# A change to a kernel

A Trainium2 kernel in raw Bass. Each change is traced through the code before it is run; then its result is given, and at the end why.

## The inputs

From the reference program:

~~~python
D_MODEL = 2048
BATCH = 1
SEQ = 256
DEPTH = 1
DEC_BATCH = 8
DEC_SEQ = 4
PAST_LEN = 2048
PAGE_SIZE = 128
N_MEM = 256
D_MIX = D_MODEL
D_A = D_MIX // 4
D_B = D_MIX // 4
D_C = D_MIX // 2
CONV_A_WIDTH = 31
S5_GROUP = 16
S5_GROUPS = D_B // S5_GROUP
S5_STATE = 64
SSD_HEAD_DIM = 64
SSD_HEADS = D_C // SSD_HEAD_DIM
SSD_GROUPS = 2
SSD_HPG = SSD_HEADS // SSD_GROUPS
SSD_STATE = 128
SSD_CONV_WIDTH = 4
SSD_CHUNK = 128
D_XBC = D_C + 2 * SSD_GROUPS * SSD_STATE
D_IN = 2 * D_A + D_B + D_C + D_XBC + SSD_HEADS
IN_SPLITS = (D_A, 2 * D_A, 2 * D_A + D_B, 2 * D_A + D_B + D_C, 2 * D_A + D_B + D_C + D_XBC)
XA_HEADS = 4
XA_HEAD_DIM = D_MODEL // XA_HEADS
D_FF = 5504
FFN_CONV_WIDTH = 3
EPS = 1e-6
kernel_name = "hymba_style_conv_s5_ssd_hybrid_step"
~~~

The reference program's inputs, by name, type and shape:

~~~text
x_prompt: float32 [1, 256, 2048]
x_sample: float32 [8, 4, 2048]
mem_prompt: float32 [1, 256, 2048]
cache_mem_k: float32 [1, 8, 256, 4, 512]
cache_mem_v: float32 [1, 8, 256, 4, 512]
state_conv_a: float32 [1, 8, 30, 512]
state_s5_re: float32 [1, 8, 32, 64]
state_s5_im: float32 [1, 8, 32, 64]
state_conv_c: float32 [1, 8, 3, 1536]
state_ssd: float32 [1, 8, 16, 64, 128]
state_ffn_conv: float32 [1, 8, 2, 5504]
norm_mix_w: float32 [1, 2048]
w_in: float32 [1, 2048, 4112]
conv_a_w: float32 [1, 31, 512]
conv_a_b: float32 [1, 512]
ln_a_w: float32 [1, 512]
ln_a_b: float32 [1, 512]
s5_lam_re: float32 [1, 32, 64]
s5_lam_im: float32 [1, 32, 64]
s5_log_dt: float32 [1, 32]
s5_b_re: float32 [1, 32, 64, 16]
s5_b_im: float32 [1, 32, 64, 16]
s5_c_re: float32 [1, 32, 16, 64]
s5_c_im: float32 [1, 32, 16, 64]
s5_d: float32 [1, 512]
s5_glu_w: float32 [1, 512, 512]
s5_glu_b: float32 [1, 512]
conv_c_w: float32 [1, 4, 1536]
conv_c_b: float32 [1, 1536]
ssd_dt_bias: float32 [1, 16]
ssd_a_log: float32 [1, 16]
ssd_d: float32 [1, 16]
ssd_norm_w: float32 [1, 1024]
w_out: float32 [1, 2048, 2048]
norm_xa_w: float32 [1, 2048]
norm_mem_w: float32 [1, 2048]
xa_wq: float32 [1, 2048, 2048]
xa_wk: float32 [1, 2048, 2048]
xa_wv: float32 [1, 2048, 2048]
xa_wo: float32 [1, 2048, 2048]
norm_ffn_w: float32 [1, 2048]
ffn_w_gate: float32 [1, 2048, 5504]
ffn_w_up: float32 [1, 2048, 5504]
ffn_conv_w: float32 [1, 3, 5504]
ffn_conv_b: float32 [1, 5504]
ffn_w_down: float32 [1, 5504, 2048]
final_norm_w: float32 [2048]
~~~

## The kernel

This version passes the check below. Parts that the changes do not touch are left out, as marked.

~~~python
import math
from contextlib import ExitStack
import concourse.bass as bass
from concourse import mybir
F32 = mybir.dt.float32
F32R = mybir.dt.float32r
ALU = mybir.AluOpType
ACT = mybir.ActivationFunctionType
AX = mybir.AxisListType
P = 128
D = 2048
KT = D // P
NP, NB, NL = 256, 8, 4
NS = NB * NL
T = NP + NS
# ... lines 16 to 28 left out
NH, HP, NST = 16, 64, 128
YT = NH * HP // P
XH, XD = 4, 512
# ... lines 32 to 43 left out
SERIES = {
# ... lines 45 to 51 left out
    "dve_mixers": (("centred", 4), ("conf_read", 1), ("conf_scaled", 4), ("cat_a", 4), ("tok_read", 3),
# ... lines 53 to 60 left out
    before = 0
# ... lines 62 to 75 left out
def hymba_step(nc, I, O):
    ctx = ExitStack()
    sems = {}
    def S(name):
        name = PLACE.get(name, (name, 0))[0]
        if name not in sems:
            sems[name] = ctx.enter_context(nc.semaphore(name))
        return sems[name]
    def at(name, count):
        return S(name), count + PLACE.get(name, (name, 0))[1]
    def alloc(stack, name, shape, dt=F32):
        return stack.enter_context(nc.sbuf_tensor(name, shape, dt))
    with ctx:
        def sb(name, shape, dt=F32):
            return alloc(ctx, name, shape, dt)
        ident = sb("ident", [P, P])
        ones = sb("ones", [P, P])
# ... lines 93 to 98 stand in the diff
        segmask = sb("segmask", [NH, T])
        prm = sb("prm", [P, 120 + 104 + 124])
        lev = ExitStack()
        mlo = alloc(lev, "mlo", [P, KT, NM], F32R)
        lev.close()
        xT = sb("xT", [P, KT, T])
        x_spill = nc.dram_tensor("x_spill", [P, KT, T], F32, kind="Internal").ap()
        ssq = sb("ssq", [P, T])
        sqt = sb("sqt", [P, T])
        rstd = sb("rstd", [P, T])
        hbuf = sb("hbuf", [P, 2, T])
        lev = ExitStack()
        raw_lo = alloc(lev, "raw_lo", [P, 4, 1024], F32R)
        lev.close()
        raw = sb("raw", [P, 4, 1024])
        msum = sb("msum", [P, 6])
        xsum = sb("xsum", [P, 2, 3])
        pairs = sb("pairs", [P, 2])
        gcol_b = sb("gcol_b", [P, 4])
# ... lines 118 to 123 left out
        lev = ExitStack()
# ... lines 125 to 130 left out
        lev = ExitStack()
# ... lines 132 to 134 left out
        hhi = sb("hhi", [P, KT, T], F32R)
        hlo = sb("hlo", [P, KT, T], F32R)
        lev = ExitStack()
        xtok = alloc(lev, "xtok", [P, 3, D])
        lev.close()
        lev = ExitStack()
# ... lines 141 to 143 left out
        lev = ExitStack()
# ... lines 145 to 147 left out
        kT = sb("kT", [P, KT, NM])
        vtok = sb("vtok", [P, MT, D])
# ... lines 150 to 153 left out
        lev = ExitStack()
        hT = alloc(lev, "hT", [P, KT, T])
        lev.close()
        lev = ExitStack()
# ... lines 158 to 162 left out
        xc = alloc(mixers, "xc", [P, 12, T])
        wdt = alloc(mixers, "wdt", [P, KT, NH])
        dtr = alloc(mixers, "dtr", [NH, 3, T])
        tokT = alloc(mixers, "tokT", [P, 9, NH])
        diag = alloc(mixers, "diag", [NH, NH])
        hcol = alloc(mixers, "hcol", [NH, 4])
        R_DT, R_CS, R_END = [dtr[:, i, :] for i in range(3)]
        R_RAW, R_EXP, R_LN, R_W, R_T = [zs[0:NH, i, :] for i in (3, 4, 5, 6, 7)]
        lev = ExitStack()
        rows = alloc(lev, "rows", [P, 3, P])
# ... lines 173 to 180 left out
        lev = ExitStack()
# ... lines 182 to 198 left out
        lev = ExitStack()
        xdt = alloc(lev, "xdt", [P, 3, NH * HP])
        xds = alloc(lev, "xds", [P, NH * HP])
        btok = alloc(lev, "btok", [P, 3, 2, NST])
        cb = alloc(lev, "cb", [P, 2, 2, P])
        cbs = alloc(lev, "cbs", [NS, 2, NS])
        pvT = alloc(lev, "pvT", [P, NH * HP])
        ecl = alloc(lev, "ecl", [P, NH])
        dec = alloc(lev, "dec", [P, 2, NP])
        decs = alloc(lev, "decs", [NS, 2, NS])
        eb = alloc(lev, "eb", [P, P + NS])
# ... lines 210 to 216 stand in the diff
        qm = alloc(lev, "qm", [P, KT, NB, NS])
        lev.close()
        whi = sb("whi", [P, 2, 1024], F32R)
        wlo = sb("wlo", [P, 2, 1024], F32R)
        lev = ExitStack()
        over = ExitStack()
        osum = alloc(over, "osum", [P, XD])
        over.close()
# ... lines 225 to 235 left out
        lev = ExitStack()
# ... lines 237 to 241 left out
        lev = ExitStack()
# ... lines 243 to 253 left out
        lev = ExitStack()
# ... lines 255 to 265 left out
        def turned_p(t):
            flat = pTm[:, t, :, :].rearrange("p b x -> p (b x)")
            first = flat[:, 0:7 * (P + NL)].rearrange("p (b x) -> p b x", x=P + NL)[:, :, 0:P]
            src = B[6 + t][:, 0:P].rearrange("p (h b l) -> p b h l", h=XH, b=NB)
            return ((first.rearrange("p b (h c) -> p b h c", c=NS)[:, :, :, 0:NL], src[:, 0:7]),
                    (pTm[:, t, 7, :].rearrange("p (h c) -> p h c", c=NS)[:, :, NS - NL:NS], src[:, 7]))
        B = [ctx.enter_context(nc.psum_tensor(f"bank{i}", [P, 512], F32)) for i in range(8)]
        def v3(ap, n):
            return ap.rearrange("p (a b) -> p a b", b=n)
        def vsplit(ap, n):
            return ap.rearrange("p (a b) -> p a b", a=n)
        def up_sample(t):
            return v3(up[:, t, UP:UP + NB * US], US)
        def xb(t):
            return xbr_a[:, t, :] if t < 7 else xbr_b[:, t - 7, :]
        def xbr_sample(t):
            return v3(xb(t)[:, XP:XP + NB * XS], XS)
# ... lines 283 to 290 left out
        DG = 8
# ... lines 292 to 342 left out
        def _(sp):
# ... lines 344 to 346 left out
            def first_states():
# ... lines 348 to 350 left out
                def hist_load(dst, src):
                    sp.dma_start(dst, src).then_inc(S("hist_loaded"), 16)
# ... lines 353 to 448 left out
            for half in range(2):
                c0 = half * DG * P
                def down(f, j):
                    sp.wait_ge(*at("w_lo", NB_DOWN + half * FT + f - 3))
                    slot = (NB_DOWN + half * FT + j) % 4
                    src = wd[f, :, c0:c0 + DG * P] if isinstance(f, int) \
                        else wd[bass.ds(f, 1), :, c0:c0 + DG * P].rearrange("a p n -> p (a n)")
                    sp.dma_start(raw[:, slot, :], src).then_inc(S(f"raw_loaded{slot}"), 16)
# ... lines 457 to 462 left out
            for n in range(4):
                for t in range(3):
# ... lines 465 to 469 left out
                    dst = O["y_prompt"][0, t * P:(t + 1) * P, n * 512:(n + 1) * 512] if t < 2 \
                        else O["y_sample"].rearrange("b l d -> (b l) d")[:, n * 512:(n + 1) * 512]
                    sp.dma_start(dst, yst[0:w, 3 * (n % 2) + t, :]).then_inc(S(f"st_y{n % 2}"), 16)
# ... lines 473 to 475 left out
        def _(pool):
            me = Own(pool, S("pool_step"))
            me.step(pool.memset(ident[:, :], 0.0))
# ... lines 479 to 481 left out
            me.step(pool.memset(bmask[:, :], 1.0))
# ... lines 483 to 485 left out
            me.step(pool.affine_select(out=ident[:, :], in_=ident[:, :], compare_op=ALU.not_equal, fill=1.0,
# ... lines 487 to 489 left out
            vneg = v3(negs[:, :], NL)
# ... lines 491 to 509 left out
                    me.link(pool.tensor_tensor(sqt[:, :], xT[:, k, :], xT[:, k, :], ALU.mult))
                    q = pool.tensor_tensor(ssq[:, :], ssq[:, :], sqt[:, :], ALU.add)
                    if k == tiles - 1:
                        q.then_inc(S("ssq_done"), 1)
                    else:
                        me.link(q)
            for h in range(XH):
                rows_h = bmask[NS * h:NS * (h + 1), :]
                me.link(pool.affine_select(out=rows_h, in_=rows_h, compare_op=ALU.is_ge, fill=0.0,
# ... lines 519 to 524 stand in the diff
                if j >= 1:
                    pool.wait_ge(*at("s5_h", 2 * j))
                pool.tensor_tensor(hAB[:, 0, :, :], g_, tabC[:, j, :].unsqueeze(1).to_broadcast([P, 2, NP]),
                                   ALU.mult).then_inc(S("s5_prod"), 1)
                pool.tensor_tensor(hAB[:, 1, :, :], g_, tabS[:, j, :].unsqueeze(1).to_broadcast([P, 2, NP]),
                                   ALU.mult).then_inc(S("s5_prod"), 1)
            pool.wait_ge(*at("s5_hs", 1))
            for i in range(2):
                last = hsr[:, i, :, :].rearrange("p j (b l) -> p b j l", l=NL)[:, :, :, NL - 1]
                pool.tensor_copy(s0s[:, i, :].rearrange("p (b j) -> p b j", j=SJ), last).then_inc(S("s5_fin"), 1)
            me.link(pool.memset(sqt[:, :], 0.0))
            for j in range(YT):
                g = j // 4
                for h in range(2):
                    pool.wait_ge(*at("decay", 4 * j + 2 * h + 1))
                    pool.tensor_tensor(vsplit(dec[:, h, :], 2), vsplit(dec[:, h, :], 2),
                                       cb[:, :, g, :], ALU.mult).then_inc(S("mixed"), 1)
                    pool.wait_ge(*at("decay", 4 * j + 2 * h + 2))
                    pool.tensor_tensor(decs[:, h, :], decs[:, h, :], cbs[:, g, :], ALU.mult)\
                        .then_inc(S("mixed"), 1)
# ... lines 545 to 547 left out
                pool.tensor_tensor(s0[:, j % 2, :, :], s0[:, j % 2, :, :],
                                   last.unsqueeze(2).to_broadcast([P, NB, NST]), ALU.mult)\
                    .then_inc(S("s0_decayed"), 1)
            for j in range(YT):
                pool.wait_ge(*at("gated", j + 1))
                dst = ssq if j < 4 else sqt
                me.link(pool.tensor_tensor(hbuf[:, 1, :], zs[:, j, :], zs[:, j, :], ALU.mult))
                q = pool.tensor_tensor(dst[:, :], dst[:, :], hbuf[:, 1, :], ALU.add)
# ... lines 556 to 585 left out
        def _(pe):
            def mm(out, l, r, start=True, stop=True):
                return pe.matmul(out, lhsT=l, rhs=r, start=start, stop=stop)
            pe.wait_ge(*at("consts", 1))
            pe.wait_ge(*at("x_loaded", 48))
            for k in range(KT):
                bk = B[4 + k % 3]
                if k >= 3:
                    pe.wait_ge(*at("s0_turned", k - 2))
                for t in range(2):
                    pe.transpose(bk[:, t * P:(t + 1) * P], xtok[:, t, k * P:(k + 1) * P], ident[:, :])
                if k == KT - 1:
                    pe.wait_ge(*at("mix_loaded", 16))
                    pe.transpose(B[0][:, 0:KT], rows[0:KT, 0, :], ident[0:KT, 0:KT])
                pe.transpose(bk[:, NP:T], xtok[0:NS, 2, k * P:(k + 1) * P], ident[0:NS, 0:NS]).then_inc(S("s0_t"), 1)
            pe.wait_ge(*at("norm_r", 2))
            for t in range(3):
                w = P if t < 2 else NS
                q = mm(B[7][:, t * P:t * P + w], xsum[0:w, 1, t:t + 1].to_broadcast([w, P]), ident[0:w, 0:w])
            q.then_inc(S("sum_mm"), 1)
            def in_group(g, hook):
                for s in range(8):
# ... lines 608 to 610 left out
                    for m in range(GM):
                        if s == 0 and g > 0:
                            pe.wait_ge(*at("in_read", 4 * (g - 1) + m + 1))
                        for kk in range(2):
                            if g == 0 and m == 0:
                                pe.wait_ge(*at("hmix", 2 * s + kk + 1))
                            q = mm(B[m][:, 0:T], w[:, kk, m * P:(m + 1) * P], hT[:, 2 * s + kk, :],
# ... lines 618 to 626 left out
            def s5_in(j):
# ... lines 628 to 631 left out
                for i in range(2):
                    l, r = s5_lhs(i, j)
                    q = pe.matmul(B[4 + j % 2][:, i * NP:(i + 1) * NP], lhsT=l, rhs=uT[r:r + 32, j // 4, 0:NP],
                                  start=True, stop=True, tile_position=(r, 0))
                q.then_inc(S("s5_in"), 1)
            def s5_out(j):
                jt, r = j // 4, 32 * (j % 4)
                bk = B[6 + jt % 2]
# ... lines 640 to 644 left out
                for i in range(2):
                    pe.wait_ge(*at("s5_h", 2 * j + i + 1))
                    q = pe.matmul(bk[r:r + 32, 0:NP], lhsT=cT[:, i, jt, r:r + 32], rhs=hri[:, j % 2, i, :],
                                  start=i == 0, stop=i == 1, tile_position=(0, r))
                q.then_inc(S("s5_h_used"), 1)
                for i in range(2):
                    q = pe.matmul(bk[r:r + 32, NP:T], lhsT=cT[:, i, jt, r:r + 32], rhs=hsr[:, i, j, :],
                                  start=i == 0, stop=i == 1, tile_position=(0, r))
                if j % 4 == 3:
                    q.then_inc(S("s5_y"), 1)
            def conf_sum(name, src, bk):
                for t in range(4):
                    pe.wait_ge(*at(name, t + 1))
                    q = mm(B[bk][:, 0:T], ones[:, :], src[:, t, :], t == 0, t == 3)
                q.then_inc(S("conf_mm"), 1)
            def export(r):
# ... lines 661 to 665 left out
                if r == 4:
                    pe.wait_ge(*at("s5_fin", 2))
                    for i in range(2):
                        pe.transpose(B[4][0:SJ, i * P:(i + 1) * P], fin[:, i, :], ident[:, :])
                    for i in range(2):
                        q = pe.transpose(B[5][:, i * P:(i + 1) * P], s0s[:, i, :], ident[:, :])
                else:
                    for t in range(4):
                        if r == 0:
                            pe.transpose(B[4][0:HA, t * P:(t + 1) * P], up[:, t, UP - HA:UP], ident[:, :])
                        else:
                            pe.transpose(B[4][0:HC, t * P:(t + 1) * P], xb(4 * (r - 1) + t)[:, XP - HC:XP],
                                         ident[:, :])
                    for t in range(4):
                        if r == 0:
                            q = pe.transpose(B[5][0:NS, t * P:(t + 1) * P], new_a[:, t * NS:(t + 1) * NS],
                                             ident[:, :])
                        else:
                            c0 = (4 * (r - 1) + t) * NB * HC
                            q = pe.transpose(B[5][0:NB * HC, t * P:(t + 1) * P], new_c[:, c0:c0 + NB * HC],
                                             ident[:, :])
                q.then_inc(S("ex_mm"), 1)
            def glu(m):
                if m == 0:
                    pe.wait_ge(*at("glu_loaded", 16))
                bk = B[4 + m % 2]
                if m >= 2:
                    pe.wait_ge(*at("s5_gate", m - 1))
                for k in range(4):
                    if m == 0:
                        pe.wait_ge(*at("s5_gelu", k + 1))
                    q = mm(bk[:, 0:T], glu_w[:, k, m * P:(m + 1) * P], uT[:, k, :], k == 0, k == 3)
                q.then_inc(S("glu_mm"), 1)
            def hook_in(x):
                if x == 1:
                    pe.wait_ge(*at("rows_loaded", 16 * 17))
                    pe.wait_ge(*at("rows_spread", 2))
                    pe.transpose(B[6][:, 0:120], rows[0:120, 0, :], ident[0:120, 0:120])
                    pe.transpose(B[6][:, 120:224], rows[0:104, 1, :], ident[0:104, 0:104])
                    pe.transpose(B[6][:, 224:348], rows[0:124, 2, :], ident[0:124, 0:124]).then_inc(S("s0_t"), 1)
                    pe.wait_ge(*at("wdt_loaded", 16))
                    for k in range(KT):
                        pe.wait_ge(*at("hmix", k + 1))
                        q = mm(B[7][0:NH, 0:T], wdt[:, k, :], hT[:, k, :], k == 0, k == KT - 1)
                    q.then_inc(S("dt_mm"), 1)
                if x == 2:
                    pe.wait_ge(*at("s0_turned", 17))
                    pe.wait_ge(*at("hist_loaded", 16 * 9))
                    for i in range(2):
                        q = pe.transpose(B[4][:, i * P:(i + 1) * P], srow[:, i, :], ident[:, :])
                    q.then_inc(S("s0_t"), 1)
                    for c in range(2):
                        for t in range(4):
                            q = pe.transpose(B[5 + c][:, t * 120:(t + 1) * 120], harow[:, c, t * P:(t + 1) * P],
                                             ident[0:120, 0:120])
                        q.then_inc(S("s0_t"), 1)
                if x == 4:
                    pe.wait_ge(*at("s0_turned", 18))
                    for t in range(12):
                        q = pe.transpose(B[4][:, t * 24:(t + 1) * 24], hcrow[:, t * P:(t + 1) * P],
                                         ident[0:24, 0:24])
                    q.then_inc(S("s0_t"), 1)
                if x == 7:
# ... lines 729 to 731 left out
                    for i in range(4):
                        for t in range(4):
                            src = bpad[:, i, 4 * t:4 * t + 4, :].rearrange("p a b -> p (a b)") if i < 2 \
                                else cpad[:, i - 2, t, :, :].rearrange("p a b -> p (a b)")
                            q = pe.transpose(B[4 + i][:, t * P:(t + 1) * P], src, ident[:, :])
                        q.then_inc(S("s0_t"), 1)
                if x == 10:
                    pe.wait_ge(*at("s0_turned", 25))
                    pe.wait_ge(*at("in_read", 4))
                    for r in range(4):
                        for i in range(2):
                            for jt in range(4):
                                l, row = s5_lhs(i, 4 * jt + r)
                                c0 = (4 * i + jt) * NS
                                q = pe.matmul(B[4 + r][:, c0:c0 + NS], lhsT=l, rhs=uT[row:row + 32, jt, NP:T],
                                              start=True, stop=True, tile_position=(row, 0))
# ... lines 748 to 766 left out
            def turn_mem(pair):
                if pair == 0:
                    pe.wait_ge(*at("memn", 2))
                    pe.wait_ge(*at("ex_read", 10))
                elif pair == 2:
                    pe.wait_ge(*at("conf_read", 1))
                elif pair >= 4:
                    pe.wait_ge(*at("m_lo", 2 * (pair - 1)))
                for k in (2 * pair, 2 * pair + 1):
                    for t in range(MT):
                        q = pe.transpose(mem_bank(pair)[:, (k % 2) * NM + t * P:(k % 2) * NM + (t + 1) * P],
                                         mtok[:, t, k * P:(k + 1) * P], ident[:, :])
# ... lines 779 to 796 stand in the diff
                    if c == 0:
                        pe.wait_ge(*at("in_read", 32))
# ... lines 799 to 811 stand in the diff
                    for g in range(2):
                        mm(B[6][:, (2 * c + g) * P:(2 * c + g + 1) * P], xc[:, 8 + g, c * P:(c + 1) * P],
                           xc[:, 10 + g, c * P:(c + 1) * P])
                for g in range(2):
                    q = mm(B[7][0:NS, g * NS:(g + 1) * NS], xc[:, 8 + g, NP:T], xc[:, 10 + g, NP:T])
                q.then_inc(S("cb_mm"), 1)
            def chunk_state(c):
                pe.wait_ge(*at("xds", c + 1))
                pe.wait_ge(*at("btok", 3))
                if c == 0:
                    pe.wait_ge(*at("xdt", 6))
                else:
                    pe.wait_ge(*at("st_read", 2))
                for g in range(2):
                    q = mm(B[2 + g][:, :], btok[:, c, g, :], xds[:, g * 512:(g + 1) * 512])
                q.then_inc(S("st_mm"), 1)
            def final_state():
                pe.wait_ge(*at("st_read", 4))
                for j in range(YT):
                    q = pe.transpose(B[2 + j // 4][:, (j % 4) * P:(j % 4 + 1) * P], xds[:, j * P:(j + 1) * P], ident[:, :])
                q.then_inc(S("st_mm"), 1)
            def kv_group(g, hook):
                for s in range(8):
# ... lines 835 to 838 left out
                    for t in range(MT):
# ... lines 840 to 843 left out
                        for kk in range(2):
# ... lines 845 to 848 left out
                            mm(B[t][:, :], xh, wh[:, kk, :], k == 0, False)
                            mm(B[t][:, :], xh, wl[:, kk, :], False, False)
                            q = mm(B[t][:, :], xl, wh[:, kk, :], False, k == KT - 1)
# ... lines 852 to 856 left out
            def k_turn(g):
                for i in range(2):
# ... lines 859 to 861 left out
                    for d in range(2):
                        for t in range(MT):
                            c0 = g * GW + (2 * i + d) * P
                            q = pe.transpose(B[6 + i][:, d * NM + t * P:d * NM + (t + 1) * P],
                                             vtok[:, t, c0:c0 + P], ident[:, :])
                    q.then_inc(S("k_t"), 1)
            def head_bcast(h, n=P):
                return ident[0:NH, h:h + 1].to_broadcast([NH, n])
            def ssd_a(j):
                for h in range(2):
# ... lines 872 to 875 left out
                    mm(B[2 + h][:, 0:T], head_bcast(2 * j + h), R_CS).then_inc(S("abc"), 1)
                if j > 0:
                    pe.wait_ge(*at("yo_read", j))
                else:
                    pe.wait_ge(*at("tok_read", 3))
                for h in range(2):
                    q = pe.matmul(B[4][HP * h:HP * (h + 1), 0:P + NS], lhsT=head_bcast(2 * j + h, HP),
                                  rhs=R_CS[:, P:T], start=True, stop=True, tile_position=(0, HP * h))
                q.then_inc(S("ebc"), 1)
                pe.wait_ge(*at(f"s0_loaded{j % 2}", 16 * (j // 2 + 1)))
                pe.wait_ge(*at("kT_read", (2, 4, 0, 6, 8)[j]) if j < 5 and j != 2 else at("upd_read", 2 * j))
                for b in range(NB):
                    q = pe.transpose(B[6 + b // 4][:, (b % 4) * P:(b % 4 + 1) * P], s0[:, j % 2, b, :], ident[:, :])
                    if b % 4 == 3:
                        q.then_inc(S("s0_t_mm"), 1)
            def ssd_b(j):
                g = j // 4
                if j > 0:
# ... lines 894 to 909 stand in the diff
                for b in range(NB):
                    q = mm(B[4][:, 384 + NL * b:384 + NL * (b + 1)], s0T[:, b, :],
# ... lines 912 to 920 stand in the diff
                    pe.wait_ge(*at("gate_sq", g + 1))
                    if g == 0:
                        pe.wait_ge(*at("seg", 48))
                    mm(B[2 + g][:, 0:T], ones[:, :], (ssq if g == 0 else sqt)[:, :]).then_inc(S("gate_mm"), 1)
            def hook_kv(y):
                if y < 4:
                    turn_mem(4 + y)
                if y == TOKENS_AT:
# ... lines 929 to 940 left out
                if j is not None:
                    if j == 0:
                        pe.wait_ge(*at("xds", 3))
# ... lines 944 to 982 left out
            def mean_square(n):
                def after(s):
                    if s == 4:
                        pe.wait_ge(*at("ssq_done", n))
                        mm(B[4][:, 0:T], ones[:, :], ssq[:, :]).then_inc(S("sum_mm"), 1)
# ... lines 988 to 997 left out
            def scores(n):
# ... lines 999 to 1001 left out
                for d in range(4):
                    q = mm(B[n % 2][:, 0:NM], qT[:, 4 * h + d, l * P:(l + 1) * P], kT[:, 4 * h + d, :],
                           d == 0, d == 3)
                q.then_inc(S("scores"), 1)
            def p_turn(n):
# ... lines 1007 to 1009 left out
                for t in range(MT):
                    c0 = (n % 2) * NM + t * P
                    q = pe.transpose(B[2][:, c0:c0 + P], pr[:, n % 2, t * P:(t + 1) * P], ident[:, :])
                q.then_inc(S("p_t"), 1)
            def p_values(n, part=range(4)):
# ... lines 1015 to 1018 left out
                for d in part:
                    for t in range(MT):
                        c0 = (4 * h + d) * P
                        q = mm(B[4][:, d * P:(d + 1) * P], vtok[:, t, c0:c0 + P], pT[:, n % 2, t, :],
# ... lines 1023 to 1025 left out
            def turn_k(q):
# ... lines 1027 to 1029 left out
                for i in range(2):
# ... lines 1031 to 1033 left out
                    for hh in range(2):
                        for t in range(MT):
                            c0 = (4 * (2 * i + hh) + d) * P
                            x = pe.transpose(B[5 + u % 3][:, hh * NM + t * P:hh * NM + (t + 1) * P],
                                             cache(b)[:, t, c0:c0 + P], ident[:, :])
                    x.then_inc(S("kc_t"), 1)
            def sample_scores(q):
# ... lines 1041 to 1045 left out
                for h in range(XH):
                    x = pe.matmul(B[3][NS * h:NS * (h + 1), 0:NM], lhsT=qm[:, 4 * h + d, b, :],
                                  rhs=kc[:, (2 * q + h // 2) % 4, h % 2, :], start=q == 0, stop=q == KQ - 1,
                                  tile_position=(0, NS * h))
                x.then_inc(S("s_scores"), 1)
            def sample_values(b):
                pe.wait_ge(*cache_loaded(NB + b))
                for t in range(MT):
                    for h in range(XH):
                        x = pe.matmul(B[3][NS * h:NS * (h + 1), 0:XD], lhsT=pTm[:, t, b, NS * h:NS * (h + 1)],
                                      rhs=cache(NB + b)[:, t, h * XD:(h + 1) * XD],
                                      start=b == 0 and t == 0, stop=b == NB - 1 and t == MT - 1,
                                      tile_position=(0, NS * h))
# ... lines 1059 to 1075 left out
            for n in range(N_IN_K, 8 + 1):
# ... lines 1077 to 1080 left out
                if n == N_IN_K:
                    pe.wait_ge(*at("ps_norm", 1))
                    for t in range(MT):
                        x = pe.transpose(B[6 + t][:, 0:P], prs[:, t * P:(t + 1) * P], ident[:, :])
# ... lines 1085 to 1094 left out
            for d in range(4):
                x = pe.transpose(B[5][:, d * P:(d + 1) * P], osum[:, d * P:(d + 1) * P], ident[:, :])
# ... lines 1097 to 1101 left out
            def ff_columns(s):
# ... lines 1103 to 1105 left out
                for i in range(2):
                    q = pe.transpose(B[5][:, i * 86:(i + 1) * 86], frow[:, i, :], ident[0:86, 0:86])
                q.then_inc(S("ff_t"), 1)
                for r in range(2):
                    lo, hi_ = (0, 32) if r == 0 else (32, FT)
                    for t in range(lo, hi_):
                        q = pe.transpose(B[6 + r][:, (t - lo) * 16:(t - lo + 1) * 16], fhrow[:, t * P:(t + 1) * P],
                                         ident[0:16, 0:16])
# ... lines 1114 to 1127 left out
            for r in range(11):
                if r >= 8:
                    pe.wait_ge(*at("fx_read", r - 7))
                for t in range(4 * r, min(4 * r + 4, FT)):
                    q = pe.transpose(B[r % 8][0:18, (t % 4) * P:(t % 4 + 1) * P], gcol[:, t, :], ident[:, :])
# ... lines 1133 to 1183 left out
        def _(sc_):
            a = sc_.activation
            me = Own(sc_, S("act_step"))
            def row_load(dst, src):
                sc_.dma_start(dst, src).then_inc(S("rows_loaded"), 16)
            def tiles(ap):
                return ap.rearrange("(k p) -> k p", p=P)
            sc_.dma_start(rows[0:16, 0, :], tiles(I["norm_mix_w"][0])).then_inc(S("mix_loaded"), 16)
# ... lines 1192 to 1213 left out
            sc_.dma_start(hcol[:, 0:1], I["ssd_a_log"][0].unsqueeze(1)).then_inc(S("hcol_loaded"), 16)
            sc_.dma_start(hcol[:, 1:2], I["ssd_dt_bias"][0].unsqueeze(1)).then_inc(S("hcol_loaded"), 16)
# ... lines 1216 to 1232 left out
            def in_evac(g):
                for m in range(GM):
                    sc_.wait_ge(*at("in_acc", 4 * g + m + 1))
                    bk = B[m]
# ... lines 1237 to 1259 left out
            def first_tap(dst, dst_s, src, src_s, w, b, name):
                a(dst, src, ACT.Identity, scale=w, bias=b).then_inc(S(name), 1)
# ... lines 1262 to 1336 left out
            for t in range(12):
                sc_.wait_ge(*at("conv_c_taps", t + 1))
                a(xc[:, t, :], xc[:, t, :], ACT.Silu).then_inc(S("conv_c"), 1)
# ... lines 1340 to 1345 left out
            def mem_hi(k):
                sc_.wait_ge(*at("mem_t", k // 2 + 1))
                bk = B[4 + k // 2 if k < 8 else 6 + (k // 2) % 2]
# ... lines 1349 to 1396 left out
            def ssd_decay(j):
# ... lines 1398 to 1400 left out
                for h in range(2):
                    sc_.wait_ge(*at("seg", 6 * j + 3 * h + 2))
                    a(dec[:, h, :], dec[:, h, :], ACT.Exp).then_inc(S("decay"), 1)
                    sc_.wait_ge(*at("seg", 6 * j + 3 * h + 3))
                    a(decs[:, h, :], decs[:, h, :], ACT.Exp).then_inc(S("decay"), 1)
            def ssd_states(j):
# ... lines 1407 to 1413 left out
                for i in range(2):
# ... lines 1415 to 1417 left out
                    a(s0T[:, 4 * i:4 * i + 4, :], v3(B[6 + i][:, :], P), ACT.Copy).then_inc(S("s0_T"), 1)
# ... lines 1419 to 1501 left out
            def p_copy(n):
# ... lines 1503 to 1505 left out
                a(pT[:, n % 2, :, :], v3(B[2][:, (n % 2) * NM:(n % 2 + 1) * NM], P), ACT.Copy).then_inc(S("pT"), 1)
            def o_hi(n):
                h, l = divmod(n, 2)
                sc_.wait_ge(*at("pv", n + 1))
                a(hhi[:, 4 * h:4 * h + 4, l * P:(l + 1) * P], v3(B[4][:, :], P), ACT.Copy).then_inc(S("o_hi"), 1)
# ... lines 1511 to 1517 left out
            for q in range(KQ + 2):
                if q < KQ:
# ... lines 1520 to 1522 left out
                    a(kc[:, (2 * q) % 4, :, :], v3(B[5 + (2 * q) % 3][:, :], NM), ACT.Copy).then_inc(S("kc_a"), 1)
# ... lines 1524 to 1532 left out
            for n in range(N_IN_K, 8 + 1):
# ... lines 1534 to 1540 left out
                if n == N_IN_K:
                    sc_.wait_ge(*at("pTm_zero", 1))
                    sc_.wait_ge(*at("ps_t", 1))
                    for dst, src in turned_p(0):
                        a(dst, src, ACT.Copy).then_inc(S("pTm_a"), 1)
# ... lines 1546 to 1651 left out
        def _(v):
# ... lines 1653 to 1764 left out
            ts(R_RAW, B[7][0:NH, 0:T], hcol[:, 1:2], None, ALU.add).then_inc(S("dt_read"), 1)
# ... lines 1766 to 1783 left out
            for c0, n, w in ((0, 2, P), (NP, NB, NL)):
                seg_ = R_CS[:, c0:c0 + n * w].rearrange("p (a b) -> p a b", b=w)
                q = tt(R_END[:, c0:c0 + n * w].rearrange("p (a b) -> p a b", b=w),
                       seg_[:, :, w - 1:w].to_broadcast([NH, n, w]), seg_, ALU.subtract)
# ... lines 1788 to 1791 left out
            v.tensor_scalar(diag[:, :], ident[0:NH, 0:NH], hcol[:, 3:4], None, ALU.mult).then_inc(S("dt_rows"), 1)
            turned(20, *[(xbr_sample(t)[:, :, 0:HC], v3(B[4][:, t * 24:(t + 1) * 24], HC)) for t in range(12)])
            for i in range(4):
                turned(21 + i, ((bT if i < 2 else cT)[:, i % 2, :, :], v3(B[4 + i][:, :], P)))
# ... lines 1796 to 1800 left out
            while n < NP:
                er, ei = sc[:, 16, :], sc[:, 17, :]
                step = min(n, 32)
                for o in range(0, n, step):
                    e_r = er.unsqueeze(2).to_broadcast([P, SJ, step])
                    e_i = ei.unsqueeze(2).to_broadcast([P, SJ, step])
# ... lines 1807 to 1835 left out
            a_r = sc[:, 12, :].unsqueeze(2).to_broadcast([P, SJ, NB])
            a_i = sc[:, 13, :].unsqueeze(2).to_broadcast([P, SJ, NB])
# ... lines 1838 to 1873 left out
            for j in range(SJ):
                v.wait_ge(*at("s5_in", j + 1))
                ps = v3(B[4 + j % 2][:, :], NP)
                tt(tAB[:, 0, :, :], ps, tabC[:, j, :].unsqueeze(1).to_broadcast([P, 2, NP]), ALU.mult)\
                    .then_inc(S("s5_turned"), 1)
                tt(tAB[:, 1, :, :], ps, tabS[:, j, :].unsqueeze(1).to_broadcast([P, 2, NP]), ALU.mult)\
# ... lines 1880 to 1887 left out
                mag = sc[:, 14, j:j + 1].to_broadcast([P, NP])
# ... lines 1889 to 1918 left out
            for t in range(4):
# ... lines 1920 to 1922 left out
                weights = prm[:, C_CAW + 4 + t:C_CAW + 4 * WA:4].unsqueeze(1).unsqueeze(1)\
                    .to_broadcast([P, NB, NL, HA])
# ... lines 1925 to 1951 left out
            def conv_c(t):
                v.wait_ge(*at("tap_c", 2 * t + 2))
                for w in range(1, WC):
                    wc = col(C_CCW + 12 * w + t)
                    me.step(stt(xc[:, t, 0:NP], xb(t)[:, w:w + NP], wc, xc[:, t, 0:NP], ALU.mult, ALU.add))
                    vs = vsplit(xc[:, t, NP:T], NB)
# ... lines 1958 to 1980 left out
            def mem_lo(k):
                v.wait_ge(*at("m_hi", k - k % 2 + 2))
                bk = B[4 + k // 2 if k < 8 else 6 + (k // 2) % 2]
                stt(mlo[:, k, :], bk[:, (k % 2) * NM:(k % 2 + 1) * NM], col(C_MEM + k), mhi[:, k, :].bitcast(F32),
# ... lines 1985 to 1993 left out
            for k in range(2, 8):
                mem_lo(k)
            def per_head(q, c, w, h0=0, n=NH):
                return tokT[0:w, 3 * q + c, h0:h0 + n].unsqueeze(2).to_broadcast([w, n, HP])
            def token_columns():
                v.wait_ge(*at("st_s5", 64))
                v.wait_ge(*at("st_conv_a", 32))
                v.wait_ge(*at("st_conv_c", 96))
                v.wait_ge(*at("tok_mm", 1))
# ... lines 2003 to 2013 stand in the diff
                       per_head(0, c, w, 8 * hf, 8), ALU.mult).then_inc(S("xdt"), 1)
                v.wait_ge(*at("b_t", c + 1))
                v.tensor_copy(btok[0:w, c, :, :], v3(B[5][0:w, 0:2 * P], P)).then_inc(S("btok"), 1)
                if c == 2:
                    v.wait_ge(*at("xdt", 6))
                    tt(v3(xds[:, :], HP), v3(xdt[:, 0, :], HP), per_head(2, 0, P), ALU.mult).then_inc(S("xds"), 1)
            def chunk_state(c):
                v.wait_ge(*at("st_mm", c + 1))
                if c == 0:
                    for g in range(2):
                        v.tensor_copy(pvT[:, g * 512:(g + 1) * 512], B[2 + g][:, :]).then_inc(S("st_read"), 1)
                    tt(v3(xds[:, :], HP), v3(xdt[:, 1, :], HP), per_head(2, 1, P), ALU.mult).then_inc(S("xds"), 1)
                else:
                    v.wait_ge(*at("st_read", 2))
                    me.link(tt(v3(xds[:, :], HP), v3(pvT[:, :], HP), ecl[:, :].unsqueeze(2).to_broadcast([P, NH, HP]),
                               ALU.mult))
                    for g in range(2):
                        part = xds[:, g * 512:(g + 1) * 512]
                        tt(part, B[2 + g][:, :], part, ALU.add).then_inc(S("st_read"), 1)
            def final_state():
                v.wait_ge(*at("st_mm", 3))
# ... lines 2035 to 2042 stand in the diff
                    .then_inc(S("cb_read"), 1)
# ... lines 2044 to 2051 stand in the diff
                    v.wait_ge(*at("abc", hd + 1))
                    if j > 0:
                        v.wait_ge(*at("y_mm", 2 * (j - 1) + h + 1))
                    for c in range(2):
                        stt(dec[:, h, c * P:(c + 1) * P], B[2 + h][:, c * P:(c + 1) * P],
                            tokT[:, 3 + c, hd:hd + 1], negmask[:, :], ALU.subtract, ALU.add).then_inc(S("seg"), 1)
                    stt(decs[:, h, :], B[2 + h][0:NS, NP:T], tokT[0:NS, 5, hd:hd + 1], negs[:, :],
                        ALU.subtract, ALU.add).then_inc(S("seg"), 1)
            def ssd_b(j):
                v.wait_ge(*at("yo_mm", j + 1))
                tt(yo[:, :], B[4][:, 256:256 + P + NS], eb[:, :], ALU.mult).then_inc(S("yo_read"), 1)
                me.link(stt(hbuf[:, 0, :], xc[:, j, :], col(C_SSDD + j), B[5][:, 0:T], ALU.mult, ALU.add))
# ... lines 2064 to 2066 left out
            def ssd_update(j):
                v.wait_ge(*at("upd_mm", j + 1))
                v.wait_ge(*at("s0_decayed", j + 1))
                for i in range(2):
                    part = s0[:, j % 2, 4 * i:4 * i + 4, :]
                    tt(part, v3(B[6 + i][:, :], NST), part, ALU.add).then_inc(S("upd_read"), 1)
                if j == 3:
                    masked_b(1)
# ... lines 2075 to 2122 left out
            def split(g, s, width=GW):
                v.wait_ge(*at("w_hi", 8 * g + (s + 1)))
                wsl = slice(0, 2 * width)
# ... lines 2126 to 2192 left out
            def row_max(src, n, name):
                me.link(v.reduce_max(sm[:, n, 0:1], src, axis=AX.X))
# ... lines 2195 to 2204 left out
            def o_lo(n):
                h, l = divmod(n, 2)
                v.wait_ge(*at("o_hi", n + 1))
                tt(hlo[:, 4 * h:4 * h + 4, l * P:(l + 1) * P], v3(B[4][:, :], P),
                   hhi[:, 4 * h:4 * h + 4, l * P:(l + 1) * P].bitcast(F32), ALU.subtract).then_inc(S("o_lo"), 1)
            v.memset(qm[:, 0:KT // 2, :, :], 0.0).then_inc(S("qm_zero_v"), 1)
            for q in range(KQ + 2):
                if q < KQ:
# ... lines 2213 to 2216 left out
                    v.tensor_copy(kc[:, u % 4, :, :], v3(B[5 + u % 3][:, :], NM)).then_inc(S("kc_v"), 1)
# ... lines 2218 to 2226 left out
            for n in range(N_IN_K, 8 + 1):
# ... lines 2228 to 2237 left out
                if n == N_IN_K:
                    v.wait_ge(*at("pTm_zero", 1))
                    v.wait_ge(*at("ps_t", 1))
                    for dst, src in turned_p(1):
                        v.tensor_copy(dst, src).then_inc(S("pTm_v"), 1)
# ... lines 2243 to 2254 left out
            def ffn_columns():
                v.wait_ge(*at("ff_t", 1))
                v.tensor_copy(fprm[:, :, :], v3(B[5][:, 0:4 * FT], FT)).then_inc(S("ff_cols"), 1)
# ... lines 2258 to 2272 left out
            def taps(i, m):
# ... lines 2274 to 2291 left out
                v.tensor_copy(v3(gc[:, 2:18], 2), spad[:, m, :, NL:NL + 2]).then_inc(S("taps"), 1)
# ... lines 2293 to 2324 left out
            def add_half(hf):
                v.wait_ge(*at("d_slab", (hf + 1) * FT))
# ... lines 2327 to 2390 left out
~~~

## The check

Each version is built for the chip and then run in the instruction-level simulator with its race detector on. The run must end, and the outputs must be finite and agree with the reference within bounds. A version can fail by a data race, a semaphore race, a deadlock, NaN or inf, wrong values, a read of memory that it has not written, or a refusal by the build. The simulator fills memory that was never written with NaN and refuses most reads of bytes that still belong to an earlier tile.

## Change 1, to the kernel above

~~~diff
--- before.py
+++ after.py
@@ -93,6 +93,7 @@
         negmask = sb("negmask", [P, P])
         negs = sb("negs", [NS, NS])
         bmask = sb("bmask", [P, NB])
+        bsel = sb("bsel", [2 * NS, 4])
         g4 = sb("g4", [P, 4])
         gsel = sb("gsel", [P, 2])
         gneg = sb("gneg", [P, 2])
@@ -210,7 +211,7 @@
         yo = alloc(lev, "yo", [P, P + NS])
         s0 = alloc(lev, "s0", [P, 2, NB, NST])
         s0T = alloc(lev, "s0T", [P, NB, P])
-        bm = alloc(lev, "bm", [NS, NB, NST])
+        bm = alloc(lev, "bm", [2 * NS, 4, NST])
         lev.close()
         mixers.close()
         lev = ExitStack()
@@ -519,6 +520,9 @@
                                            base=0, pattern=[[-NL, NB]], channel_multiplier=1))
                 me.link(pool.affine_select(out=rows_h, in_=rows_h, compare_op=ALU.is_ge, fill=0.0,
                                            base=NL - 1, pattern=[[NL, NB]], channel_multiplier=-1))
+                if h < 2:
+                    pool.tensor_copy(bsel[NS * h:NS * (h + 1), :], rows_h[:, 4 * h:4 * h + 4]).then_inc(S("bsel"), 1)
+                    pool.wait_ge(*at("bsel", h + 1))
             for j in range(SJ):
                 pool.wait_ge(*at("s5_scanned", j + 1))
                 g_ = gri[:, j % 2, :, :]
@@ -779,18 +783,25 @@
                 q.then_inc(S("mem_t"), 1)
             for pair in range(4):
                 turn_mem(pair)
+            def twice(out, cols, unit):
+                for r in (0, NS):
+                    q = pe.matmul(out[r:r + NS, :], lhsT=cols, rhs=unit, start=True, stop=True, tile_position=(0, r))
+                return q
             def token_columns():
                 pe.wait_ge(*at("dt_rows", 1))
                 pe.wait_ge(*at("ex_read", 10))
                 for q3 in range(3):
-                    for c in range(3):
-                        w = P if c < 2 else NS
-                        q = pe.transpose(B[4][0:w, (q3 * 3 + c) * NH:(q3 * 3 + c + 1) * NH],
-                                         dtr[:, q3, c * P:c * P + w], ident[0:NH, 0:NH])
+                    for c in range(2):
+                        pe.transpose(B[4][:, (q3 * 3 + c) * NH:(q3 * 3 + c + 1) * NH],
+                                     dtr[:, q3, c * P:(c + 1) * P], ident[0:NH, 0:NH])
+                    twice(B[4][:, (q3 * 3 + 2) * NH:(q3 * 3 + 3) * NH], dtr[:, q3, NP:T], ident[0:NH, 0:NH])
                 q = mm(B[4][:, 256:256 + NH], ones[0:NH, :], diag[:, :])
                 q.then_inc(S("tok_mm"), 1)
+            def turn_tokens(out, tile, c):
+                if c < 2:
+                    return pe.transpose(out, tile[:, c * P:(c + 1) * P], ident[:, :])
+                return twice(out, tile[:, NP:T], ident[:, :])
             def token_rows(c):
-                w = P if c < 2 else NS
                 pe.wait_ge(*at("conv_c", 12))
                 for hf in range(2):
                     bk = B[2 + hf]
@@ -799,13 +810,13 @@
                     else:
                         pe.wait_ge(*at("xdt", 2 * (c - 1) + hf + 1))
                     for t in range(4):
-                        q = pe.transpose(bk[0:w, t * P:(t + 1) * P], xc[:, 4 * hf + t, c * P:c * P + w], ident[:, :])
+                        q = turn_tokens(bk[:, t * P:(t + 1) * P], xc[:, 4 * hf + t, :], c)
                     q.then_inc(S("x_t"), 1)
                 bk = B[5]
                 if c > 0:
                     pe.wait_ge(*at("btok", c))
                 for g in range(2):
-                    q = pe.transpose(bk[0:w, g * P:(g + 1) * P], xc[:, 8 + g, c * P:c * P + w], ident[:, :])
+                    q = turn_tokens(bk[:, g * P:(g + 1) * P], xc[:, 8 + g, :], c)
                 q.then_inc(S("b_t"), 1)
             def c_b():
                 for c in range(2):
@@ -894,16 +905,18 @@
                     pe.wait_ge(*at("gated", j))
                 else:
                     pe.wait_ge(*at("btok", 3))
-                for h in range(2):
-                    hd = 2 * j + h
-                    r = HP * h
-                    pe.wait_ge(*at("mixed", 4 * j + 2 * h + 2))
-                    for c in range(2):
-                        pe.matmul(B[5][r:r + HP, c * P:(c + 1) * P], lhsT=xdt[:, c, hd * HP:(hd + 1) * HP],
-                                  rhs=dec[:, h, c * P:(c + 1) * P], start=True, stop=True, tile_position=(0, r))
-                    q = pe.matmul(B[5][r:r + HP, NP:T], lhsT=xdt[0:NS, 2, hd * HP:(hd + 1) * HP],
-                                  rhs=decs[:, h, :], start=True, stop=True, tile_position=(0, r))
-                    q.then_inc(S("y_mm"), 1)
+                pe.wait_ge(*at("mixed", 4 * j + 4))
+                for c in range(3):
+                    for h in range(2):
+                        hd = 2 * j + h
+                        r = HP * h
+                        if c < 2:
+                            pe.matmul(B[5][r:r + HP, c * P:(c + 1) * P], lhsT=xdt[:, c, hd * HP:(hd + 1) * HP],
+                                      rhs=dec[:, h, c * P:(c + 1) * P], start=True, stop=True, tile_position=(0, r))
+                        else:
+                            pe.matmul(B[5][r:r + HP, NP:T], lhsT=xdt[0:NS, 2, hd * HP:(hd + 1) * HP],
+                                      rhs=decs[:, h, :], start=True, stop=True, tile_position=(0, r))\
+                                .then_inc(S("y_mm"), 1)
                 pe.wait_ge(*at("eb_ready", j + 1))
                 pe.wait_ge(*at("s0_T", 2 * j + 2))
                 mm(B[4][:, 256:256 + P], pvT[:, j * P:(j + 1) * P], xc[:, 10 + g, P:NP])
@@ -912,9 +925,12 @@
                            xc[:, 10 + g, NP + NL * b:NP + NL * (b + 1)])
                 q.then_inc(S("yo_mm"), 1)
                 pe.wait_ge(*at("masked_b", g + 1))
-                for i in range(2):
-                    q = mm(B[6 + i][:, :], xds[0:NS, j * P:(j + 1) * P],
-                           bm[:, 4 * i:4 * i + 4, :].rearrange("p b n -> p (b n)"))
+                for r in range(2):
+                    rows = slice(NS * r, NS * (r + 1))
+                    q = pe.matmul(B[6 + r][:, :],
+                                  lhsT=xds[rows, j * P:(j + 1) * P],
+                                  rhs=bm[rows, :, :].rearrange("p b n -> p (b n)"),
+                                  start=True, stop=True, tile_position=(NS * r, 0))
                 q.then_inc(S("upd_mm"), 1)
             def gate_sums():
                 for g in range(2):
@@ -2003,11 +2019,11 @@
                 src = B[4][:, 0:9 * NH].rearrange("p (q c h) -> p q c h", q=3, c=3)
                 dst = tokT[:, :, :].rearrange("p (q c) h -> p q c h", q=3)
                 v.tensor_copy(dst[:, :, 0:2, :], src[:, :, 0:2, :]).then_inc(S("tok_read"), 1)
-                v.tensor_copy(dst[0:NS, :, 2, :], src[0:NS, :, 2, :]).then_inc(S("tok_read"), 1)
+                v.tensor_copy(dst[0:2 * NS, :, 2, :], src[0:2 * NS, :, 2, :]).then_inc(S("tok_read"), 1)
                 v.tensor_copy(ecl[:, :], B[4][:, 256:256 + NH]).then_inc(S("tok_read"), 1)
                 v.wait_ge(*at("tok_read", 3))
             def token_rows(c):
-                w = P if c < 2 else NS
+                w = P if c < 2 else 2 * NS
                 for hf in range(2):
                     v.wait_ge(*at("x_t", 2 * c + hf + 1))
                     tt(v3(xdt[0:w, c, hf * 512:(hf + 1) * 512], HP), v3(B[2 + hf][0:w, :], HP),
@@ -2035,8 +2051,8 @@
                 me.step(v.tensor_copy(s0T[:, 0:4, :], v3(B[2][:, :], P)))
                 v.tensor_copy(s0T[:, 4:8, :], v3(B[3][:, :], P)).then_inc(S("st_out"), 1)
             def masked_b(g):
-                tt(bm[:, :, :], btok[0:NS, 2, g, :].unsqueeze(1).to_broadcast([NS, NB, NST]),
-                   bmask[0:NS, :].unsqueeze(2).to_broadcast([NS, NB, NST]), ALU.mult).then_inc(S("masked_b"), 1)
+                tt(bm[:, :, :], btok[0:2 * NS, 2, g, :].unsqueeze(1).to_broadcast([2 * NS, 4, NST]),
+                   bsel[:, :].unsqueeze(2).to_broadcast([2 * NS, 4, NST]), ALU.mult).then_inc(S("masked_b"), 1)
             def c_b():
                 v.wait_ge(*at("cb_mm", 1))
                 v.tensor_copy(cb[:, :, :, :], B[6][:, :].rearrange("p (c g n) -> p c g n", c=2, g=2))\
@@ -2044,8 +2060,9 @@
                 v.tensor_copy(cbs[:, :, :], v3(B[7][0:NS, 0:2 * NS], NS)).then_inc(S("cb_read"), 1)
             def sample_tokens():
                 v.wait_ge(*at("btok", 3))
+                v.wait_ge(*at("bsel", 2))
                 masked_b(0)
-                tt(v3(xds[0:NS, :], HP), v3(xdt[0:NS, 2, :], HP), per_head(2, 2, NS), ALU.mult).then_inc(S("xds"), 1)
+                tt(v3(xds[0:2 * NS, :], HP), v3(xdt[0:2 * NS, 2, :], HP), per_head(2, 2, 2 * NS), ALU.mult)                    .then_inc(S("xds"), 1)
             def ssd_a(j):
                 for h in range(2):
                     hd = 2 * j + h
~~~

### Trace

1. Hunks in order.
 - `bsel` [64, 4] F32 is added, 16 bytes per partition.
 - `bm` goes from [32, 8, 128] to [64, 4, 128].
 - Pool copies slices of `bmask` into `bsel` and increments and waits on semaphore `bsel`.
 - PE: `twice` and `turn_tokens` replace the transposes of the sample tokens (banks 4, 2, 3, 5).
 - PE `ssd_b`: one wait on `mixed`, loops swapped (bank 5, `y_mm`); the update matmuls use row tiles 0 and 32 (banks 6, 7, `upd_mm`).
 - DVE: `tok_read`, `xdt`, `btok`, `bm`, `xds` now cover 64 partitions, with a wait for `bsel` at 2.

2. Space and layout. `bm` falls from 8*128*4 = 4096 bytes to 4*128*4 = 2048 bytes per partition, and it is the last tile of its level. `bsel`, with its 16 bytes, lies below everything allocated after it. Other levels share the space and are partly left out, so the total cannot be formed. The tile uses partitions 32 to 63 of bytes already reserved on all partitions.

3. Does Pool write `bsel` from finished mask rows? The lines just before are `me.link(pool.affine_select(out=rows_h ...))`. The body of `Own` is left out, but `me.link(pool.tensor_tensor(sqt...))` is followed by a bare `pool.tensor_tensor(ssq, ssq, sqt)`, so `link` includes the wait. For h=0, `bsel[0:32]` takes columns 0:4; for h=1, `bsel[32:64]` takes columns 4:8; h=2 and 3 copy nothing. Row x of each block is 1 where 4b <= x <= 4b+3, so the second half selects b = 4 to 7. The increments give 1, then 2, with a wait at 1 and at 2, all from Pool. Operands lie in SBUF on equal partitions, legal for Pool. DVE waits for 2 before `masked_b(0)`, and `masked_b(1)` comes later on DVE, so it is covered too.

4. Does `twice` compute the transpose? For token columns `lhsT=dtr[:, q3, NP:T]` is [16, 32] and the unit is [16, 16]; `lhsT.T @ I` is [32, 16], written to partitions 0:32 and 32:64 of bank 4. For q3=0 the columns are 32:48, for q3=2 they are 128:144, below the 256 where `diag` lands. For token rows `lhsT=xc[:, 4*hf+t, 256:288]` is [128, 32] and `ident` is [128, 128]; out is [32, 128] per copy. The tile position (0, 32) agrees with output start 32. Both operands are F32 and the output is F32 in PSUM. Multiplying finite values by an identity brings no other value in.

5. Could `start=True` in those tiles damage a neighbour? The Trainium skill's PSUM page says that the flag clears written bits, not data, over the bank and the quadrants written. No matmul in banks 2 to 5 of this phase uses `start=False` across those writes, so the cleared bits affect nothing. The copies in quadrants 0 and 1 are column tiles of one bank, which that page permits.

6. Are all 64 rows produced before DVE reads them? In `token_columns`, DVE waits `tok_mm` at 1, issued after all three q3, then copies `src[0:64, :, 2, :]`. In `token_rows(2)`, w=64; it waits `x_t` 5 and 6 and `b_t` 3, all after both copies. Its second input `tokT[0:64, 2, ...]` follows `tok_read` 3. `btok[0:64, 2]` and `xdt[0:64, 2]` are thus filled. Rows 64:128 at c=2 are neither written nor read: the readers use `0:NS` or `0:2*NS`. The number of increments per name is unchanged, so offsets for `tok_read` in `SERIES` still hold.

7. Does the wider `xds` overwrite something still needed? `final_state` on PE transposes all 128 partitions of `xds`, ending in `st_mm` 3; DVE waits for that in `final_state`. The call order is left out, but the old write to rows 0:32 already clashed with the same transposes, so rows 32:64 of these instructions rest on the same wait. The first PE read of the new rows comes in `ssd_b`, after `masked_b`. The `xds` write itself follows `masked_b(0)` on DVE; for j=0 the printed lines of `hook_kv` wait `xds` at 3, and chunk 0, chunk 1 and samples are increments 1, 2 and 3. That closes the new rows as well as the old.

8. Can the joined `mixed` wait hang? At j=0 it needs 4, at j=3 it needs 16, at j=7 it needs 32; Pool gives 4 per j. Pool's share for j needs `decay`, then `seg`, then DVE's waits for `y_mm` up to 2(j-1)+2 = 2j, which `ssd_b(j-1)` raised. Nothing for j needs `y_mm` 2j+1. There is no cycle.

9. Does the swapped order break `y_mm`? For j=0 the order is c0h0, c0h1, c1h0, c1h1, c2h0 (+1), c2h1 (+1). Value 1 frees `dec[:, 0]` and `decs[:, 0]`, all of whose readers were issued at or before c2h0. The TensorE page states that matmuls complete in program order, so they are finished. Value 2 does the same for h=1. Halves of bank 5 are partitions 0:64 and 64:128, column tiles of the same bank; none accumulates. The column ranges 0:128, 128:256 and 256:288 are unchanged.

10. The update. r=0: K = partitions 0:32, `xds[0:32, j*128:...]` is [32, 128], `bm[0:32]` flattens to [32, 512], into bank 6, tile (0, 0). r=1: partitions 32:64 into bank 7, tile (32, 0). Row b' of bank 7 is sample 4+b', as `ssd_update` expects with `4 * i`. Each output fills exactly 2 KiB. Is there a row-tile clash in one bank? The two tiles target different banks, and earlier transposes into 6 and 7 were waited for through `s0_T` at 2j+2. `upd_mm` sits only on r=1; by the same completion order r=0 is done.

11. Reuse of `bm`. `masked_b(1)` comes at j=3 after DVE waits `upd_mm` 4, so both row tiles have read group 0; PE at j=4 waits `masked_b` 2. The DVE inputs `btok[0:64, 2, g]` and `bsel` both start at partition 0 and broadcast to [64, 4, 128], matching `bm`.

12. Names. `rows = slice(...)` in `ssd_b` hides the tile `rows`; it is local to that nested function, which uses the tile nowhere, while `hook_in` keeps the outer one. One more semaphore is allocated; the total in use is left out.

13. Weighing: no fault follows from the printed lines. The riskiest new access is the paired row-tile update reading `xds[32:64]` and `bm[32:64]`; `masked_b`, `xds` 3 and `bsel` 2 close its data, and separate banks close the collision. What remains is the unseen space and semaphore totals. The forecast is a pass.

Verdict before the run: it passes the check (chance of passing: 83 in 100).

### Result

The version passed the check. It also gave the right result on a Trainium2 chip.

## Why change 1 passed

A near version failed with a data race:

~~~text
PsumBankConflict: PSUM bank conflict (core 0): PE WRITE(bank6) and the earlier PE WRITE(bank6) both use PSUM bank 6, partitions 0-31, and nothing orders them: the earlier instruction is PE instruction #1166 and engine PE is only synchronized with PE instructions through #1126. PSUM collision: two Tensor Engine matmuls from different row tiles (stationary operands at SBUF partitions 0 and 32, tiling mode 32x128) write the same PSUM bank quadrant (partitions 0-127 and 0-127) without ordering. The PE array runs different row tiles of one tiling mode concurrently; on trn2 this is NRT error 1004 (PSUM_COLLISION) at 4 or more fp32 columns per matmul and silently wrong sums at 1-2 columns.
[cut]
~~~

From that version to this one (the hunks that bear on the fault; 7 others are left out):

~~~diff
--- before.py
+++ after.py
@@ -212,5 +212,5 @@
         s0 = alloc(lev, "s0", [P, 2, NB, NST])
         s0T = alloc(lev, "s0T", [P, NB, P])
-        bm = alloc(lev, "bm", [P, 2, NST])
+        bm = alloc(lev, "bm", [2 * NS, 4, NST])
         lev.close()
         mixers.close()
@@ -925,7 +926,7 @@
                 q.then_inc(S("yo_mm"), 1)
                 pe.wait_ge(*at("masked_b", g + 1))
-                for r in range(4):
+                for r in range(2):
                     rows = slice(NS * r, NS * (r + 1))
-                    q = pe.matmul(B[6 + r // 2][:, (r % 2) * 2 * NST:(r % 2 + 1) * 2 * NST],
+                    q = pe.matmul(B[6 + r][:, :],
                                   lhsT=xds[rows, j * P:(j + 1) * P],
                                   rhs=bm[rows, :, :].rearrange("p b n -> p (b n)"),
@@ -2050,6 +2052,6 @@
                 v.tensor_copy(s0T[:, 4:8, :], v3(B[3][:, :], P)).then_inc(S("st_out"), 1)
             def masked_b(g):
-                tt(bm[:, :, :], btok[:, 2, g, :].unsqueeze(1).to_broadcast([P, 2, NST]),
-                   bsel[:, :].unsqueeze(2).to_broadcast([P, 2, NST]), ALU.mult).then_inc(S("masked_b"), 1)
+                tt(bm[:, :, :], btok[0:2 * NS, 2, g, :].unsqueeze(1).to_broadcast([2 * NS, 4, NST]),
+                   bsel[:, :].unsqueeze(2).to_broadcast([2 * NS, 4, NST]), ALU.mult).then_inc(S("masked_b"), 1)
             def c_b():
                 v.wait_ge(*at("cb_mm", 1))
~~~

The easiest place to break is the update in `ssd_b`. Its two matmuls read stationary operands at SBUF partitions 0 and 32, `lhsT=xds[rows, j * P:(j + 1) * P]` with `tile_position=(NS * r, 0)`, so they are different row tiles that the array runs concurrently. Each writes all 128 partitions of its output. What keeps them apart is `B[6 + r][:, :]`: row tile 0 writes bank 6 and row tile 32 writes bank 7, each filling 512 fp32 columns.

The near version looped over four row tiles and wrote `B[6 + r // 2]`, so r=0 and r=1 both used bank 6, in column halves 0:256 and 256:512. The message names exactly this: stationary operands at partitions 0 and 32, both writing bank 6. Disjoint columns did not help. By the same index r=2 and r=3 would share bank 7; no message shows that pair.

The deciding rule is that two row tiles may not write one PSUM bank quadrant at the same time. The message and the PSUM skill page both state it. This version also ran correctly on a chip.

The trace in hindsight. The wording "Row b'" in step 10 is wrong, since sample 4+b' is a block of 128 columns of bank 7. Step 10 decided the case: it asked for "a row-tile clash in one bank" and closed it with "The two tiles target different banks", the very difference from the near version. Step 9's reliance on program-order completion holds, and step 10 rightly uses it for `upd_mm` too: the TensorE page states it for packed tiles, but it does not prevent a bank clash while they run.

Steps 3 (body of `Own`), 5 (what else uses banks 2 to 5 in that phase), 7 (call order) and 12 (semaphore total) rest partly on left-out lines. The pass settles the build-side doubts on space and semaphores, and showed no race in those steps. The chip's right result supports the pairing.

To carry over. When a matmul is split into row tiles (operands starting at different 32-partition offsets), compute the output bank for every tile index: concurrent row tiles whose outputs share a quadrant need different banks, and disjoint columns in one bank do not suffice.
